# Transformer layer: chunked state-space scan, top-k masked attention and feed-forward block

A Trainium2 kernel in Tile, and a series of changes to it. Each change is traced through the code, then its result is given.

The kernel handles 512 tokens as NB = 4 blocks of 128 partitions, and most fp32 matmul operands are split into a high and a low float32r part so that `mm3` sums three products in PSUM. After the first norm it computes top-k index scores, then a state-space scan over G = 4 head groups whose `ssd_chain` runs through the four chunks, then attention and the feed-forward block. TensorE writes PSUM tiles of two tags, mm and ch, with 4 one-bank slots each; ScalarE and VectorE evacuate them, GpSimd works on SBUF only, and DMAs load weights and shift data between partitions. `weave` interleaves projection steps with the scan's chain in the order in which the code is traced. Dependencies on tiles, and the slots of each tag, order the engines; the code writes no semaphores.

## The inputs

The reference program's inputs, by name, type and shape:

~~~text
x: float32 [1, 512, 1024]
rel_bias: float32 [32, 16]
norm_mix: float32 [1, 1024]
w_in: float32 [1, 1024, 8936]
kv_norm: float32 [1, 128]
w_uk: float32 [1, 16, 64, 128]
w_uv: float32 [1, 16, 64, 128]
conv_ssm_w: float32 [1, 4, 3072]
conv_ssm_b: float32 [1, 3072]
dt_bias: float32 [1, 32]
a_log: float32 [1, 32]
d_skip: float32 [1, 32]
ssm_norm: float32 [1, 2048]
w_att_out: float32 [1, 1024, 1024]
w_ssm_out: float32 [1, 2048, 1024]
w_out: float32 [1, 1024, 1024]
norm_ffn: float32 [1, 1024]
w_ffn_up: float32 [1, 1024, 5632]
conv_ffn_w: float32 [1, 3, 5632]
conv_ffn_b: float32 [1, 5632]
w_ffn_down: float32 [1, 2816, 1024]
norm_final: float32 [1024]
~~~

## The kernel

This version passes the check below. Parts that the changes do not touch are left out, as marked.

~~~python
import math
from contextlib import ExitStack
import numpy as np
import concourse.bass as bass
import concourse.tile as tile
from concourse import mybir
F32 = mybir.dt.float32
R32 = mybir.dt.float32r
AF = mybir.ActivationFunctionType
OP = mybir.AluOpType
P = 128
S = 512
NB = S // P
D = 1024
KD = D // P
H = 16
HI = 8
G = 4
HG = 8
NF = 22
EPS = 1e-6
NEG = -1e30
BUCKETS = 32
MAXDIST = 128
UW = 383
SEG = (0, 128, 512, 896)
SEGW = 1408
_P = {}
# ... lines 29 to 33 left out
NPRM = _off
_C = {}
# ... lines 36 to 39 left out
NCST = _off
NKEEP = 384
def _body(ctx, tc, x, prm_d, cst_d, nfin_d, wI_d, wX_d, wSO_d, wQ_d, wG_d, wAO_d, wO_d, wUp_d, wDn_d,
# ... lines 43 to 45 left out
    PS = bass.MemoryType.PSUM
    const = enter(tc.tile_pool(name="const", bufs=1))
    big = enter(tc.tile_pool(name="big", bufs=1))
    wp = enter(tc.tile_pool(name="wp", bufs=3))
    dram = enter(tc.tile_pool(name="dram", bufs=1, space=bass.MemoryType.DRAM))
    pm = enter(tc.tile_pool(name="pm", bufs=4, space=PS))
    pc = enter(tc.tile_pool(name="pc", bufs=4, space=PS))
    def mmt(name):
        return pm.tile([P, 512], F32, tag="mm", name=name)
    def cht(name):
        return pc.tile([P, 512], F32, tag="ch", name=name)
    def f(t):
        return t.bitcast(F32)
    prm = const.tile([P, NPRM], F32, tag="prm", name="prm")
    cst = const.tile([P, NKEEP], F32, tag="cst", name="cst")
    def pv(n, a=0, b=None):
        o, w = _P[n]
        return prm[:, o + a:o + (w if b is None else b)]
    def cv(n):
        o, w = _C[n]
        return cst[:, o:o + w]
    ident = cv("ident")
    def split(hi, lo, src, lo_eng=None):
        nc.scalar.activation(hi, src, AF.Copy)
        (lo_eng or nc.vector).tensor_tensor(lo, src, f(hi), OP.subtract)
    wcnt = [0]
    def weight(src, w=1024):
        i = wcnt[0]
        wcnt[0] += 1
        raw = wp.tile([P, w], F32, tag="wr", name=f"wr{i}", bufs=2)
        nc.sync.dma_start(raw, src)
        hi = wp.tile([P, w], R32, tag="wh", name=f"wh{i}", bufs=3)
        lo = wp.tile([P, w], R32, tag="wl", name=f"wl{i}", bufs=3)
        split(hi, lo, raw, lo_eng=nc.gpsimd)
        return hi, lo
    def mm3(ps, terms):
        seq = [(a[0], b[0]) for a, b in terms] + [(a[0], b[1]) for a, b in terms] + [(a[1], b[0]) for a, b in terms]
        for i, (l, r) in enumerate(seq):
            nc.tensor.matmul(ps, l, r, start=(i == 0), stop=(i == len(seq) - 1))
    def rsqrt(dst, ss, scale, eps, n, pool):
        t = pool.tile([P, n], F32, tag="rsq", name="rsq")
        nc.vector.tensor_scalar(t, ss, scale, eps, OP.mult, OP.add)
        nc.gpsimd.tensor_tensor(dst, t, mhalf[:, :n], OP.pow)
    mhalf = const.tile([P, 8], F32, tag="mhalf", name="mhalf")
    nc.vector.memset(mhalf, -0.5)
    actT = [(big.tile([P, S], R32, tag=f"ah{k}", name=f"hTh{k}"), big.tile([P, S], R32, tag=f"al{k}", name=f"hTl{k}"))
            for k in range(KD)]
    def norm_T(xts, gname, dst, pool, sq, scl):
        for hf in range(2):
            alloc = mmt if hf == 0 else cht
            ps = [alloc(f"nT{gname}{hf}{i}").rearrange("p (k n) -> p k n", k=2) for i in range(KD // 2)]
            for bb in range(2):
                b = 2 * hf + bb
                xn = pool.tile([P, D], F32, tag="xn", name=f"xn{gname}{b}", bufs=4)
                ss = pool.tile([P, 1], F32, tag="nss", name=f"nss{gname}{b}", bufs=4)
                rs = pool.tile([P, 1], F32, tag="nrs", name=f"nrs{gname}{b}", bufs=4)
                if sq[b] == "v":
                    nc.vector.scalar_tensor_tensor(xn, xts[b], 1.0, xts[b], OP.mult, OP.mult, accum_out=ss)
                else:
                    nc.scalar.activation(xn, xts[b], AF.Square, accum_out=ss)
                rsqrt(rs, ss, 1.0 / D, EPS, 1, pool)
                if scl[b] == "a":
                    nc.scalar.activation(xn, xts[b], AF.Copy, scale=rs)
                else:
                    nc.vector.tensor_scalar(xn, xts[b], rs, None, OP.mult)
                for k in range(KD):
                    nc.tensor.transpose(ps[k // 2][:, k % 2, bb * P:(bb + 1) * P], xn[:, k * P:(k + 1) * P], ident)
            hs = slice(hf * 256, (hf + 1) * 256)
            for k in range(KD):
                g = pv(gname, k, k + 1)
                p_ = ps[k // 2][:, k % 2, :]
                nc.scalar.activation(dst[k][0][:, hs], p_, AF.Copy, scale=g)
                nc.vector.scalar_tensor_tensor(dst[k][1][:, hs], p_, g, f(dst[k][0][:, hs]), OP.mult, OP.subtract)
    def proj_half(ps, w, hf):
        hs = slice(hf * 256, (hf + 1) * 256)
        mm3(ps[:, hs], [((w[0][:, k * P:(k + 1) * P], w[1][:, k * P:(k + 1) * P]),
                         (actT[k][0][:, hs], actT[k][1][:, hs])) for k in range(KD)])
    def proj_T(ps, w):
        mm3(ps, [((w[0][:, k * P:(k + 1) * P], w[1][:, k * P:(k + 1) * P]), actT[k]) for k in range(KD)])
    mid_stack = ExitStack()
    mid = mid_stack.enter_context(tc.tile_pool(name="mid", bufs=1, side="right"))
    ckvT = (mid.tile([P, S], R32, tag="ckh", name="ckh"), mid.tile([P, S], R32, tag="ckl", name="ckl"))
    widx = const.tile([P, NB, HI], F32, tag="widx", name="widx")
    msk = mid.tile([P, SEGW], F32, tag="msk", name="msk")
    acD = dram.tile([P, P], F32, tag="acD", name="acD")
    uD = dram.tile([H, UW], F32, tag="uD", name="uD")
    skD = dram.tile([H, P, UW], F32, tag="skD", name="skD")
    ys2 = [big.tile([P, 2, S], F32, tag=f"ys{k}", name=f"ys{k}") for k in range(KD // 2)]
    yssm = [ys2[k // 2][:, k % 2, :] for k in range(KD)]
    yps = ExitStack()
    yp = yps.enter_context(tc.tile_pool(name="yp", bufs=1, side="right"))
    dtS = yp.tile([P, NB, 32], F32, tag="dtS", name="dtS")
    acS = yp.tile([P, NB, 32], F32, tag="acS", name="acS")
    expaq = yp.tile([P, NB, 32], F32, tag="expaq", name="expaq")
    dst8 = yp.tile([P, NB, 32], F32, tag="dst8", name="dst8")
    cdec = yp.tile([P, NB, 32], F32, tag="cdec", name="cdec")
    with tc.tile_pool(name="n1", bufs=2) as n1:
        cs1 = n1.tile([P, NCST - NKEEP], F32, tag="cs1", name="cs1", bufs=1)
        tri, ones, oh = cs1[:, 0:128], cs1[:, 128:256], cs1[:BUCKETS, 256:256 + UW]
        xts = [n1.tile([P, D], F32, tag="x", name=f"x{b}", bufs=4) for b in range(NB)]
        def load_x(b):
            nc.sync.dma_start(xts[b], x[b * P:(b + 1) * P, :])
        load_x(0)
        nc.sync.dma_start(cst, cst_d[:, :NKEEP])
        load_x(1)
        w0 = weight(wI_d[0])
        load_x(2)
        load_x(3)
        w1 = weight(wI_d[1])
        nc.sync.dma_start(prm, prm_d)
        nc.sync.dma_start(cs1, cst_d[:, NKEEP:])
        norm_T(xts, "gmix", actT, n1, "vava", "aavv")
        ps = mmt("pkidx")
        psc = mmt("pcr")
        for hf in range(2):
            proj_half(ps, w0, hf)
            proj_half(psc, w1, hf)
        KI = yp.tile([P, S], R32, tag="yTh0", name="KI")
        kl = n1.tile([P, S], R32, tag="kl", name="kIl", bufs=1)
        nc.scalar.activation(KI[0:64], ps[0:64], AF.Copy)
        nc.vector.tensor_tensor(kl[0:64], ps[0:64], f(KI[0:64]), OP.subtract)
        nc.sync.dma_start(f(KI[64:128]), f(kl[0:64]))
        sw = n1.tile([P, S], F32, tag="sw", name="sw", bufs=1)
        nc.scalar.activation(sw[64:104], ps[64:104], AF.Copy)
        pw = cht("pw")[:, :NB * 40].rearrange("p (a b) -> p a b", a=NB)
        for b in range(NB):
            nc.tensor.transpose(pw[:, b, :], sw[64:104, b * P:(b + 1) * P], ident[64:104, 64:104])
        nc.vector.tensor_copy(widx, pw[:, :, 0:8])
        nc.vector.tensor_tensor(dtS, pw[:, :, 8:40], pv("dtb").unsqueeze(1).to_broadcast([P, NB, 32]), OP.add)
        crT = n1.tile([P, S], F32, tag="crT", name="crT", bufs=1)
        nc.vector.tensor_copy(crT, psc)
        def latent():
            ckv = n1.tile([P, NB, 128], F32, tag="ckv", name="ckv", bufs=1)
            css = n1.tile([P, NB], F32, tag="css", name="css", bufs=1)
            crs = n1.tile([P, NB], F32, tag="crs", name="crs", bufs=1)
            junk = n1.tile([P, 128], F32, tag="junk", name="junk", bufs=1)
            pcs = cht("pcs").rearrange("p (a b) -> p a b", a=NB)
            for b in range(NB):
                nc.tensor.transpose(pcs[:, b, :], crT[:, b * P:(b + 1) * P], ident)
            for b in range(NB):
                nc.scalar.activation(junk, pcs[:, b, :], AF.Square, accum_out=css[:, b:b + 1])
            rsqrt(crs, css, 1.0 / 128, EPS, 4, n1)
            for b in range(NB):
                nc.vector.scalar_tensor_tensor(ckv[:, b, :], pcs[:, b, :], crs[:, b:b + 1], pv("kvg"), OP.mult, OP.mult)
            pk = cht("pckv")
            for b in range(NB):
                nc.tensor.transpose(pk[:, b * P:(b + 1) * P], ckv[:, b, :], ident)
            nc.scalar.activation(ckvT[0], pk, AF.Copy)
            nc.vector.tensor_tensor(ckvT[1], pk, f(ckvT[0]), OP.subtract)
        dx = dtS.rearrange("p a b -> p (a b)")
        e = n1.tile([P, 128], F32, tag="sp_e", name="sp_e", bufs=1)
        z = n1.tile([P, 128], F32, tag="sp_z", name="sp_z", bufs=1)
        z2 = n1.tile([P, 128], F32, tag="sp_z2", name="sp_z2", bufs=1)
        pl = n1.tile([P, 128], F32, tag="sp_p", name="sp_p", bufs=1)
        nc.vector.scalar_tensor_tensor(e, dx, -1.0, dx, OP.mult, OP.max)
        nc.scalar.activation(e, e, AF.Exp, scale=-1.0)
        nc.vector.tensor_scalar(z, e, 2.0, None, OP.add)
        nc.vector.reciprocal(z, z)
        nc.vector.tensor_tensor(z, z, e, OP.mult)
        nc.vector.tensor_tensor(z2, z, z, OP.mult)
        nc.vector.tensor_scalar(pl, z2, 1.0 / 15, None, OP.mult)
        for n in range(6, 0, -1):
            nc.vector.scalar_tensor_tensor(pl, pl, 1.0 / (2 * n + 1), z2, OP.add, OP.mult)
        nc.vector.scalar_tensor_tensor(pl, pl, 1.0, z, OP.add, OP.mult)
        nc.vector.tensor_scalar(dx, dx, 0.0, None, OP.max)
        nc.vector.scalar_tensor_tensor(dx, pl, 2.0, dx, OP.mult, OP.add)
        av = n1.tile([P, 32], F32, tag="av", name="av", bufs=1)
        nc.scalar.activation(av, pv("alog"), AF.Exp)
        adt = n1.tile([P, NB, 32], F32, tag="adt", name="adt", bufs=1)
        nc.vector.scalar_tensor_tensor(adt, dtS, -1.0, av.unsqueeze(1).to_broadcast([P, NB, 32]), OP.mult, OP.mult)
        adf = adt.rearrange("p a b -> p (a b)")
        pa = cht("pac")
        nc.tensor.matmul(pa[:, 0:128], tri, adf, start=True, stop=True)
        nc.tensor.matmul(pa[:, 128:256], adf, tri, start=True, stop=True)
        nc.tensor.matmul(pa[:, 256:384], ones, adf, start=True, stop=True)
        acT = n1.tile([P, 128], F32, tag="acT", name="acT", bufs=1)
        nc.vector.tensor_copy(acT, pa[:, 128:256])
        nc.sync.dma_start(acD, acT)
        acf = acS.rearrange("p a b -> p (a b)")
        nc.vector.tensor_copy(acf, pa[:, 0:128])
        d8 = dst8.rearrange("p a b -> p (a b)")
        nc.vector.tensor_tensor(d8, pa[:, 256:384], acf, OP.subtract)
        nc.vector.tensor_scalar(d8, d8, 0.0, None, OP.min)
        nc.scalar.activation(d8, d8, AF.Exp)
        nc.scalar.activation(cdec.rearrange("p a b -> p (a b)"), pa[:, 256:384], AF.Exp)
        ef = expaq.rearrange("p a b -> p (a b)")
        nc.scalar.activation(ef, acf, AF.Exp)
        latent()
        pu = cht("pu")
        nc.tensor.matmul(pu[:H, :UW], pv("relb")[:BUCKETS, :], oh, start=True, stop=True)
        us = n1.tile([H, UW], F32, tag="us", name="us", bufs=1)
# ... lines 237 to 240 left out
    sd = sds.enter_context(tc.tile_pool(name="sd", bufs=2))
    def dup_q(ps, name, tags, pool, scale, bufs):
        out = []
        for hh in range(2):
            r, o = slice(64 * hh, 64 * hh + 64), slice(64 - 64 * hh, 128 - 64 * hh)
            hi = pool.tile([P, S], R32, tag=tags[2 * hh], name=f"{name}h{hh}", bufs=bufs)
            lo = pool.tile([P, S], R32, tag=tags[2 * hh + 1], name=f"{name}l{hh}", bufs=bufs)
            nc.scalar.activation(hi[r], ps[r], AF.Copy, scale=scale)
            nc.vector.scalar_tensor_tensor(lo[r], ps[r], scale, f(hi[r]), OP.mult, OP.subtract)
            nc.sync.dma_start(f(hi[o]), f(hi[r]))
            nc.sync.dma_start(f(lo[o]), f(lo[r]))
            out.append((hi, lo))
        return out
    sc = [msk[:, SEG[i]:SEG[i] + (i + 1) * P] for i in range(NB)]
    for t in range(4):
        qw = weight(wI_d[2 + t])
        ps = mmt(f"pqidx{t}")
        proj_T(ps, qw)
        qI = dup_q(ps, f"qI{t}", ("xv0", "xv1", "Ch", "Cl"), sd, 1.0, 2)
        for hh in range(2):
            h = 2 * t + hh
            for i in range(1, NB):
                n = (i + 1) * P
                pl_ = cht(f"pix{h}_{i}")[:, :n]
                nc.tensor.matmul(pl_, qI[hh][0][:, i * P:(i + 1) * P], KI[:, :n], start=True, stop=False)
                nc.tensor.matmul(pl_, qI[hh][1][:, i * P:(i + 1) * P], KI[:, :n], start=False, stop=True)
                rl = sd.tile([P, S], F32, tag="dec", name=f"rl{h}_{i}", bufs=4)
                nc.scalar.activation(rl[:, :n], pl_, AF.Relu)
                w = widx[:, i, h:h + 1]
                if h == 0:
                    nc.vector.tensor_scalar(sc[i], rl[:, :n], w, None, OP.mult)
                else:
                    nc.vector.scalar_tensor_tensor(sc[i], rl[:, :n], w, sc[i], OP.mult, OP.add)
    def topk_steps():
        out = []
        for i in range(1, NB):
            n = (i + 1) * P
            m8 = const.tile([P, 8], F32, tag="m8", name=f"m8_{i}", bufs=2)
            def rnd(i=i, n=n, m8=m8, k=0):
                if k == 0:
                    nc.vector.tensor_tensor(sc[i][:, n - P:], sc[i][:, n - P:], cv("maskc"), OP.add)
                nc.vector.max(m8, sc[i])
                nc.vector.match_replace(sc[i], m8, sc[i], -3e38)
                if k == 15:
                    nc.vector.tensor_scalar(sc[i], sc[i], -2e38, NEG, OP.is_lt, OP.mult)
                    nc.vector.tensor_scalar(sc[i], sc[i], NEG, -1.0, OP.subtract, OP.mult)
            out += [lambda r=rnd, k=k: r(k=k) for k in range(16)]
        return out
    def weave(chain, fill):
        total = sum(w for w, _ in chain) or 1
        acc = done = 0
        for w, step in chain:
            step()
            acc += w
            want = int(len(fill) * acc / total + 1e-6)
            for k in range(done, want):
                fill[k]()
            done = want
        for k in range(done, len(fill)):
            fill[k]()
    def proj_steps(name, wsrc, after, parts=2):
        st = {}
        def seq():
            wh, wl = st["w"]
            for a, b in ((wh, 0), (wh, 1), (wl, 0)):
                for k in range(KD):
                    yield a[:, k * P:(k + 1) * P], actT[k][b]
        def part(j):
            def run():
                if j == 0:
                    st["w"] = weight(wsrc)
                    st["ps"] = mmt(name)
                    st["it"] = list(seq())
                for i in range(24 * j // parts, 24 * (j + 1) // parts):
                    nc.tensor.matmul(st["ps"], *st["it"][i], start=(i == 0), stop=(i == 23))
                if j == parts - 1:
                    after(st["ps"])
            return run
        return [part(j) for j in range(parts)]
    def xbc_fill(g, X):
        def conv(j):
            def after(ps):
                ti = 6 * g + j
                u = sd.tile([P, S], F32, tag="u", name=f"u{ti}", bufs=2)
                o = 4 * ti
                nc.scalar.activation(u, ps, AF.Identity, bias=pv("cb", ti, ti + 1), scale=pv("cw", o + 3, o + 4))
                for d in (1, 2, 3):
                    nc.vector.scalar_tensor_tensor(u[:, d:], ps[:, :S - d], pv("cw", o + 3 - d, o + 4 - d), u[:, d:],
                                                   OP.mult, OP.add)
                if j < 4:
                    v = sd.tile([P, S], F32, tag=f"xv{j}", name=f"xv{ti}", bufs=(2, 2, 1, 1)[j])
# ... lines 332 to 336 left out
                hi = sd.tile([P, S], R32, tag=nm + "h", name=f"{nm}h{g}", bufs=1 + (nm == "C"))
                lo = sd.tile([P, S], R32, tag=nm + "l", name=f"{nm}l{g}", bufs=1 + (nm == "C"))
                split(hi, lo, u)
                X[nm] = (hi, lo)
                if nm == "B":
                    X["Bu"] = u
            return after
        def btrans():
            pb = cht(f"pB{g}")
            for c in range(NB):
                nc.tensor.transpose(pb[:, c * P:(c + 1) * P], X["Bu"][:, c * P:(c + 1) * P], ident)
            BS = (sd.tile([P, S], R32, tag="BSh", name=f"BSh{g}"), sd.tile([P, S], R32, tag="BSl", name=f"BSl{g}"))
            nc.scalar.activation(BS[0], pb, AF.Copy)
            nc.vector.tensor_tensor(BS[1], pb, f(BS[0]), OP.subtract)
            X["BS"] = BS
        out = []
# ... lines 353 to 359 left out
    def z_fill(g, Z):
        st = {}
        def step(q4, b2):
            def run():
                if q4 == 0 and b2 == 0:
                    st["pz"] = [mmt(f"pz{g}_{b}") for b in range(NB)]
                if b2 == 0:
                    st["w"] = weight(wX_d[10 * g + 6 + q4])
                wh, wl = st["w"]
                for b in (2 * b2, 2 * b2 + 1):
# ... lines 370 to 377 left out
                    if q4 == 3:
                        t = sd.tile([P, S], F32, tag=f"zs{b}", name=f"zs{g}_{b}", bufs=1)
# ... lines 380 to 383 left out
    def so_fill(g, yT, parts=1):
        st = {}
        def step(d, j):
            def run():
                if d % 2 == 0 and j == 0:
                    st["w"] = weight(wSO_d[4 * g + d // 2])
                if j == 0:
                    st["ps"] = mmt(f"pso{g}_{d}")
                wh, wl = st["w"]
                ps = st["ps"]
# ... lines 394 to 399 left out
                if g == 0:
                    nc.scalar.activation(yssm[d], ps, AF.Copy)
                else:
                    nc.vector.tensor_tensor(yssm[d], yssm[d], ps, OP.add)
            return run
        return [step(d, j) for d in range(KD) for j in range(parts)]
    def ssd_chain(g, X, Z, uss):
        hs = slice(g * HG, (g + 1) * HG)
        st = {"M": {}, "X2": {}, "y": {}, "xw": {}}
        def bc(t, n, r=HG):
            return t.unsqueeze(2).to_broadcast([P, r, n])
        def prep_cb():
            B, C = X["B"], X["C"]
            pcb = cht(f"pcb{g}")
            for c in range(NB):
                cs = slice(c * P, (c + 1) * P)
                mm3(pcb[:, cs], [((B[0][:, cs], B[1][:, cs]), (C[0][:, cs], C[1][:, cs]))])
            cb = sd.tile([P, NB, P], F32, tag="cb", name=f"cb{g}", bufs=1)
            nc.vector.tensor_tensor(cb, pcb.rearrange("p (a b) -> p a b", a=NB),
                                    cv("cbm").unsqueeze(1).to_broadcast([P, NB, P]), OP.mult)
            st["cb"] = cb
        def prep_x(c):
            cs = slice(c * P, (c + 1) * P)
            px = cht(f"px{g}_{c}")
            for j in range(4):
                nc.tensor.transpose(px[:, j * P:(j + 1) * P], X[j][:, cs], ident)
            px3 = px.rearrange("p (r q) -> p r q", r=HG)
            xdt = sd.tile([P, HG, 64], F32, tag="xdt", name=f"xdt{g}_{c}", bufs=1)
            nc.vector.tensor_tensor(xdt, px3, bc(dtS[:, c, hs], 64), OP.mult)
            y = sd.tile([P, HG, 64], F32, tag="y", name=f"y{g}_{c}", bufs=4)
            nc.vector.tensor_tensor(y, px3, bc(pv("dsk")[:, hs], 64), OP.mult)
            st["y"][c] = y
            for half in range(2):
                X2 = sd.tile([P, 4, 2, 64], R32, tag="X2", name=f"X2{g}_{c}_{half}", bufs=4)
                xh = xdt[:, 4 * half:4 * half + 4, :]
                nc.scalar.activation(X2[:, :, 0, :], xh, AF.Copy)
                nc.vector.tensor_tensor(X2[:, :, 1, :], xh, f(X2[:, :, 0, :]), OP.subtract)
                st["X2"][c, half] = X2
            if c < NB - 1:
                xwh = sd.tile([P, S], R32, tag="xwh", name=f"xwh{g}_{c}", bufs=1)
                xwl = sd.tile([P, S], R32, tag="xwl", name=f"xwl{g}_{c}", bufs=1)
                nc.vector.tensor_tensor(xdt, xdt, bc(dst8[:, c, hs], 64), OP.mult)
                split(xwh, xwl, xdt.rearrange("p r q -> p (r q)"), lo_eng=nc.vector)
                st["xw"][c] = (xwh, xwl)
        def prep_M(c, half):
            r0 = g * HG + 4 * half
            dec = sd.tile([P, 4, P], F32, tag="dec", name=f"dec{g}_{c}_{half}", bufs=4)
            nc.sync.dma_start(dec, bass.AP(tensor=acD.tensor, offset=acD.offset + (c * 32 + r0) * P,
                                           ap=[[0, P], [1, 4 * P]]))
            cbb = st["cb"][:, c, :].unsqueeze(1).to_broadcast([P, 4, P])
            for r in range(4):
                nc.vector.tensor_scalar(dec[:, r, :], dec[:, r, :], acS[:, c, r0 + r:r0 + r + 1], 0.0,
                                        OP.subtract, OP.min)
            nc.scalar.activation(dec, dec, AF.Exp)
            nc.vector.tensor_tensor(dec, dec, cbb, OP.mult)
            Mh = sd.tile([P, 4, P], R32, tag="Mh", name=f"Mh{g}_{c}_{half}", bufs=3)
            Ml = sd.tile([P, 4, P], R32, tag="Ml", name=f"Ml{g}_{c}_{half}", bufs=3)
            split(Mh, Ml, dec, lo_eng=nc.vector)
            st["M"][c, half] = (Mh, Ml)
        def diag(c, half):
            Mh, Ml = st["M"][c, half]
            X2 = st["X2"][c, half]
            py = cht(f"py{g}_{c}_{half}").rearrange("p (r t q) -> p r t q", r=4, t=2)
            for rr in range(4):
                nc.tensor.matmul(py[:, rr], Mh[:, rr, :], X2[:, rr], start=True, stop=False)
                nc.tensor.matmul(py[:, rr, 1, :], Ml[:, rr, :], X2[:, rr, 0, :], start=False, stop=True)
            yh = st["y"][c][:, 4 * half:4 * half + 4, :]
            nc.vector.tensor_tensor(yh, yh, py[:, :, 0, :], OP.add)
            nc.vector.tensor_tensor(yh, yh, py[:, :, 1, :], OP.add)
        def off(c):
            cs = slice(c * P, (c + 1) * P)
            C = X["C"]
            po = cht(f"po{g}_{c}")
            mm3(po, [((C[0][:, cs], C[1][:, cs]), st["H"])])
            t1 = sd.tile([P, HG, 64], F32, tag="xdt", name=f"t1{g}_{c}", bufs=1)
            nc.vector.tensor_tensor(t1, po.rearrange("p (r q) -> p r q", r=HG), bc(expaq[:, c, hs], 64), OP.mult)
            nc.gpsimd.tensor_tensor(st["y"][c], st["y"][c], t1, OP.add)
        def state(c):
            cs = slice(c * P, (c + 1) * P)
            BS = X["BS"]
            pst = cht(f"pst{g}_{c}")
            mm3(pst, [((BS[0][:, cs], BS[1][:, cs]), st["xw"][c])])
            p3 = pst.rearrange("p (r q) -> p r q", r=HG)
            if c == 0:
                st["Hs"] = sd.tile([P, HG, 64], F32, tag="Hs", name=f"Hs{g}", bufs=1)
                nc.vector.tensor_copy(st["Hs"], p3)
            else:
                nc.gpsimd.tensor_tensor(st["Hs"], st["Hs"], bc(cdec[:, c, hs], 64), OP.mult)
                nc.vector.tensor_tensor(st["Hs"], st["Hs"], p3, OP.add)
            Hh = sd.tile([P, S], R32, tag="Hh", name=f"Hh{g}_{c}", bufs=1)
            Hl = sd.tile([P, S], R32, tag="Hl", name=f"Hl{g}_{c}", bufs=1)
            split(Hh, Hl, st["Hs"].rearrange("p r q -> p (r q)"), lo_eng=nc.vector)
            st["H"] = (Hh, Hl)
        def gate(c):
            yf = st["y"][c].rearrange("p r q -> p (r q)")
            nc.vector.tensor_tensor(Z[c], yf, Z[c], OP.mult)
            nc.scalar.activation(yf, Z[c], AF.Square, accum_out=uss[:, c:c + 1])
        def steps(k):
            c, half = k // 2, k % 2
            out = []
            if half == 0 and c > 0:
                out.append((1, lambda: off(c)))
            out.append((2, lambda: diag(c, half)))
            if half == 0 and c < NB - 1:
                out.append((1, lambda: state(c)))
            if half == 0 and c > 0:
                out.append((0, lambda: gate(c - 1)))
            if k + 3 < 2 * NB:
                out.append((0, lambda: prep_M((k + 3) // 2, (k + 3) % 2)))
            if half == 0 and c < NB - 1:
                out.append((1.5, lambda: prep_x(c + 1)))
            return out
        ch = [(1, prep_cb), (0, lambda: prep_M(0, 0)), (1.5, lambda: prep_x(0)), (0, lambda: prep_M(0, 1)),
# ... lines 513 to 516 left out
    def finish(g, Z, uss, yT):
        def norm():
            urs = const.tile([P, NB], F32, tag="urs", name=f"urs{g}", bufs=2)
            rsqrt(urs, uss, 1.0 / 512, EPS, 4, const)
            for c in range(NB):
                nc.scalar.activation(Z[c], Z[c], AF.Copy, scale=urs[:, c:c + 1])
        def trans():
            for j in range(4):
                pt = cht(f"pyT{g}_{j}")
                for c in range(NB):
                    nc.tensor.transpose(pt[:, c * P:(c + 1) * P], Z[c][:, j * P:(j + 1) * P], ident)
                gv = pv("gss", 4 * g + j, 4 * g + j + 1)
                hi = yp.tile([P, S], R32, tag=f"yTh{j}", name=f"yTh{g}_{j}")
                lo = yp.tile([P, S], R32, tag=f"yTl{j}", name=f"yTl{g}_{j}")
                nc.scalar.activation(hi, pt, AF.Copy, scale=gv)
                nc.vector.scalar_tensor_tensor(lo, pt, gv, f(hi), OP.mult, OP.subtract)
                yT.append((hi, lo))
        return norm, trans
    X = {}
# ... lines 536 to 540 left out
    for g in range(G):
        Z, Xn = {}, {}
        uss = const.tile([P, NB], F32, tag="uss", name=f"uss{g}", bufs=2)
# ... lines 544 to 550 left out
        if prev is not None:
            chain.insert(3, (1.5, prev[1]))
            so = so_fill(g - 1, prev[2], 2)
        xf = xbc_fill(g + 1, Xn) if g < G - 1 else []
        rest = sorted([((i + 0.8) / len(so), s_) for i, s_ in enumerate(so)]
                      + [((i + 0.3) / len(xf), s_) for i, s_ in enumerate(xf)], key=lambda t: t[0])
        weave(chain, zf[2:] + [t[1] for t in rest])
        yT = []
        prev = finish(g, Z, uss, yT) + (yT,)
        X = Xn
# ... lines 561 to 567 left out
    def open_att():
        yps.close()
        ao = ao_stack.enter_context(tc.tile_pool(name="ao", bufs=1, side="right"))
        for k in range(KD):
            attT.append((ao.tile([P, S], R32, tag=f"ath{k}", name=f"ath{k}"),
                         ao.tile([P, S], R32, tag=f"atl{k}", name=f"atl{k}")))
    wkv = []
    def load_kv():
        for i, nm in enumerate(("uk", "uv")):
            raw = wp.tile([P, 1024], F32, tag="wr", name="wr" + nm, bufs=2)
            nc.sync.dma_start(raw, wkv_d[i])
            hi = ap_.tile([P, 1024], R32, tag=nm + "h", name=nm + "h", bufs=1)
            lo = ap_.tile([P, 1024], R32, tag=nm + "l", name=nm + "l", bufs=1)
            split(hi, lo, raw, lo_eng=nc.gpsimd)
            wkv.append((hi, lo))
    qTs, kTs, Vs, prs, PTs = {}, {}, {}, {}, {}
    KOF = (0, 512, 1024, 896)
    def v_step(qd):
        def run():
            V = ap_.tile([P, NB, 4, P], R32, tag="V", name=f"V{qd}", bufs=1)
            V4 = V.rearrange("p b (m t) q -> p (b m) (t q)", t=2)
            qs = slice(qd * 256, (qd + 1) * 256)
            for b2 in range(2):
                ps = cht(f"pV{qd}_{b2}").rearrange("p (a n) -> p a n", a=2)
                for bb in range(2):
                    bs = slice((2 * b2 + bb) * P, (2 * b2 + bb + 1) * P)
# ... lines 594 to 597 left out
                nc.scalar.activation(vh, ps4, AF.Copy)
                nc.vector.tensor_tensor(v4[:, :, 64:192].rearrange("p m (t q) -> p m t q", t=2), ps4, f(vh), OP.subtract)
            Vs[qd] = V
        return run
    def q_steps(p):
        def after(ps):
            qTs[p] = dup_q(ps, f"qT{p}", ("qh0", "ql0", "qh1", "ql1"), ap_, 0.125, 2)
        def k_step():
            ps = mmt(f"pk{p}")
            ks = slice(p * P, (p + 1) * P)
            mm3(ps, [((wkv[0][0][:, ks], wkv[0][1][:, ks]), ckvT)])
            kl = ap_.tile([P, S], R32, tag="tmp", name=f"kl{p}", bufs=1)
            kTs[p] = []
            for hh in range(2):
                r, o = slice(64 * hh, 64 * hh + 64), slice(64 - 64 * hh, 128 - 64 * hh)
                kt = ap_.tile([P, S], R32, tag=f"kT{hh}", name=f"kT{p}_{hh}")
                nc.scalar.activation(kt[r], ps[r], AF.Copy)
                nc.vector.tensor_tensor(kl[r], ps[r], f(kt[r]), OP.subtract)
                nc.sync.dma_start(f(kt[o]), f(kl[r]))
                kTs[p].append(kt)
        return proj_steps(f"pq{p}", wQ_d[p], after, 4) + [k_step]
    def gs_steps(p):
        def after(ps):
            tg = ap_.tile([P, S], F32, tag="tmp", name=f"tgs{p}", bufs=1)
            nc.scalar.activation(tg, ps, AF.Tanh, scale=0.5)
            nc.vector.scalar_tensor_tensor(yssm[p], tg, 1.0, yssm[p], OP.add, OP.mult)
        return proj_steps(f"pgs{p}", wG_d[8 + p], after, 4)
    def logits(h):
# ... lines 626 to 628 left out
        T = ap_.tile([P, 256], F32, tag="T", name=f"T{h}")
        nc.sync.dma_start(T, bass.AP(tensor=skD.tensor, offset=skD.offset + h * P * UW + 127,
                                     ap=[[UW - 1, P], [1, 256]]))
        bm = ap_.tile([P, SEGW], F32, tag="bm", name=f"bm{h}", bufs=1)
# ... lines 633 to 641 left out
        pr = ap_.tile([P, SEGW], F32, tag="pr", name=f"pr{h}")
        mx = ap_.tile([P, NB], F32, tag="mx", name=f"mx{h}")
        sm = ap_.tile([P, NB], F32, tag="sm", name=f"sm{h}")
        def lg(i):
            o, n = SEG[i], (i + 1) * P
            pl_ = cht(f"pl{h}_{i}")[:, :n]
            nc.tensor.matmul(pl_, qh[:, i * P:(i + 1) * P], kt[:, :n], start=True, stop=False)
            nc.tensor.matmul(pl_, ql[:, i * P:(i + 1) * P], kt[:, :n], start=False, stop=True)
            nc.vector.tensor_tensor_reduce(pr[:, o:o + n], pl_, bm[:, o:o + n], 1.0, -3e38, OP.add, OP.max,
                                           mx[:, i:i + 1])
        def soft():
            nc.vector.tensor_scalar(mx, mx, -1.0, None, OP.mult)
            for i in range(NB):
                o, n = SEG[i], (i + 1) * P
                nc.scalar.activation(pr[:, o:o + n], pr[:, o:o + n], AF.Exp, bias=mx[:, i:i + 1],
                                     accum_out=sm[:, i:i + 1])
            nc.vector.reciprocal(sm, sm)
            for i in range(NB):
                o, n = SEG[i], (i + 1) * P
                nc.vector.tensor_scalar(pr[:, o:o + n], pr[:, o:o + n], sm[:, i:i + 1], None, OP.mult)
            prs[h] = pr
        return [lambda i=i: lg(i) for i in range(NB)] + [soft]
    def ptrans(h):
        pr = prs[h]
        PT = (ap_.tile([P, 1280], R32, tag="PTh", name=f"PTh{h}", bufs=1),
              ap_.tile([P, 1280], R32, tag="PTl", name=f"PTl{h}", bufs=1))
        PTs[h] = PT
        def one(bk, kbs):
            pt = cht(f"pPT{h}_{bk}")
            w = 0
            for kb in kbs:
                for i in range(kb, NB):
                    nc.tensor.transpose(pt[:, w:w + P], pr[:, SEG[i] + kb * P:SEG[i] + (kb + 1) * P], ident)
                    w += P
            o = KOF[kbs[0]]
            nc.scalar.activation(PT[0][:, o:o + w], pt[:, :w], AF.Copy)
            nc.vector.tensor_tensor(PT[1][:, o:o + w], pt[:, :w], f(PT[0][:, o:o + w]), OP.subtract)
        return [lambda a=a: one(*a) for a in enumerate(((0,), (1, 3), (2,)))]
    crs = {}
    def pav_(h):
        p, hh = h // 2, h % 2
        r, o_ = slice(64 * hh, 64 * hh + 64), slice(64 - 64 * hh, 128 - 64 * hh)
        V, PT = Vs[p // 2], PTs[h]
# ... lines 685 to 691 left out
        if hh == 0:
            crs[p] = ap_.tile([P, S], F32, tag="cr", name=f"cr{p}", bufs=1)
# ... lines 694 to 696 left out
    def att_split(p):
        hi, lo = attT[p]
        s_ = crs[p]
        eng = nc.vector if p >= 6 else nc.gpsimd
        eng.tensor_tensor(s_, s_, f(lo), OP.add)
        split(hi, lo, s_, lo_eng=eng)
    sds.close()
    at = ExitStack()
    ap_ = at.enter_context(tc.tile_pool(name="at", bufs=2))
# ... lines 706 to 751 left out
    nx = nxs.enter_context(tc.tile_pool(name="nx", bufs=1, side="right"))
    mps = ExitStack()
    mp = mps.enter_context(tc.tile_pool(name="mp", bufs=1))
    mg = []
    for d in range(KD):
        ps = mmt(f"pga{d}")
        proj_T(ps, weight(wG_d[d]))
        tg = mp.tile([P, S], F32, tag="tg", name=f"tga{d}", bufs=2)
# ... lines 760 to 765 left out
        hi = mp.tile([P, S], R32, tag=f"mh{d}", name=f"mh{d}", bufs=1)
        lo = mp.tile([P, S], R32, tag=f"ml{d}", name=f"ml{d}", bufs=1)
        split(hi, lo, tg)
        mg.append((hi, lo))
    x1 = [big.tile([P, D], F32, tag=f"ys{b}", name=f"x1{b}") for b in range(NB)]
# ... lines 771 to 773 left out
    def wout(k, b, w):
        bs = slice(b * P, (b + 1) * P)
        for hf in range(2):
            ws = slice(hf * 512, (hf + 1) * 512)
            for i, (l, r) in enumerate(((mg[k][0], w[0]), (mg[k][0], w[1]), (mg[k][1], w[0]))):
                nc.tensor.matmul(po8[b][hf], l[:, bs], r[:, ws], start=(k == 0 and i == 0),
                                 stop=(k == KD - 1 and i == 2))
# ... lines 781 to 796 left out
    with tc.tile_pool(name="ff", bufs=2) as ff:
        aT = []
        for j in range(NF):
# ... lines 800 to 806 left out
            for s in range(2):
# ... lines 808 to 811 left out
                u = ff.tile([P, S], F32, tag=f"fu{s}", name=f"fu{t}")
# ... lines 813 to 820 left out
            hi = ff.tile([P, S], R32, tag=f"fh{j}", name=f"fh{j}", bufs=1)
            lo = ff.tile([P, S], R32, tag=f"fl{j}", name=f"fl{j}", bufs=1)
# ... lines 823 to 825 left out
        LAST = 3
        held = []
        def down(k, b, w, hf):
            bs = slice(b * P, (b + 1) * P)
            ws = slice(hf * 512, (hf + 1) * 512)
            for i, (l, r) in enumerate(((aT[k][0], w[0]), (aT[k][0], w[1]), (aT[k][1], w[0]))):
                nc.tensor.matmul(po8[b][hf], l[:, bs], r[:, ws], start=(k == 0 and i == 0),
                                 stop=(k == NF - 1 and i == 2))
# ... lines 834 to 839 left out
        nfin = ff.tile([P, D], F32, tag="nfin", name="nfin", bufs=1)
        nc.sync.dma_start(nfin, nfin_d)
        def last(b, ss):
            rs = ff.tile([P, 1], F32, tag="nrs", name=f"frs{b}")
            nc.vector.tensor_tensor(ss[:, 0:1], ss[:, 0:1], ss[:, 1:2], OP.add)
            rsqrt(rs, ss[:, 0:1], 1.0 / D, EPS, 1, ff)
            nc.scalar.activation(x1[b][:, :512], x1[b][:, :512], AF.Copy, scale=rs)
            nc.scalar.dma_start(out[b * P:(b + 1) * P, :512], x1[b][:, :512])
            nc.vector.scalar_tensor_tensor(x1[b][:, 512:], x1[b][:, 512:], rs, nfin[:, 512:], OP.mult, OP.mult)
            nc.sync.dma_start(out[b * P:(b + 1) * P, 512:], x1[b][:, 512:])
        for b in range(NB):
            ss = ff.tile([P, 2], F32, tag="nss", name=f"fss{b}", bufs=3)
            xn = ff.tile([P, D], F32, tag="xn", name=f"fxn{b}", bufs=1)
# ... lines 853 to 861 left out
def _bucket(dist):
    n = np.maximum(dist, 0)
    me = BUCKETS // 2
    large = me + (np.log(np.maximum(n, 1).astype(np.float32) / me) / np.float32(math.log(MAXDIST / me))
                  * (BUCKETS - me)).astype(np.int32)
    return np.where(n < me, n, np.minimum(large, BUCKETS - 1))
# ... lines 868 to 870 left out
    def put(n, v):
        o, w = _C[n]
        c[:v.shape[0], o:o + w] = v
# ... lines 874 to 880 left out
def _coltile(w):
    k, n = w.shape
    return np.ascontiguousarray(w.reshape(k // P, P, n // P, P).transpose(2, 1, 0, 3)).reshape(n // P, P, k)
def _pack(inp):
    L = {k: np.asarray(v) for k, v in inp.items()}
# ... lines 886 to 888 left out
    def rep(v):
        return np.tile(v[None, :], (P, 1))
    def cols(v):
        return v.reshape(-1, P).T
# ... lines 893 to 898 left out
    def put(n, v):
        a, b = _P[n]
        prm[:v.shape[0], a:a + b] = v
# ... lines 902 to 930 left out
def _build(arrays):
    import concourse.bacc as bacc
    nc = bacc.Bacc("TRN2", target_bir_lowering=False, num_devices=1)
    args = [nc.dram_tensor(n, a.shape, mybir.dt.from_np(a.dtype), kind="ExternalInput").ap()
            for n, a in arrays.items()]
    args.append(nc.dram_tensor("out_0_dram", (S, D), F32, kind="ExternalOutput").ap())
    with tile.TileContext(nc) as tc:
        with ExitStack() as ctx:
            _body(ctx, tc, *args)
    return nc
def kernel(**inputs):
    from concourse.bass_utils import run_bass_kernel_spmd
    arrays = _pack(inputs)
    nc = _build(arrays)
    r = run_bass_kernel_spmd(nc, [arrays], core_ids=[0])
    return r.results[0]["out_0_dram"].reshape(1, S, D)
~~~

## The check

Each version is built for the chip and then run in the instruction-level simulator with its race detector on. The run must end, and the outputs must be finite and agree with the reference within bounds. A version can fail by a data race (a PSUM bank conflict among them), a semaphore race, a deadlock, NaN or inf, wrong values, a read of memory that it has not written, or a refusal by the build. The simulator fills memory that was never written with NaN and refuses most reads of bytes that still belong to an earlier tile. Tile gives a tile its slot at its first write; tiles of one tag take their slots in the order in which the code first writes them, while other ready work may be reordered; a deadlock over slots is found when the kernel is built.

## Change 1, to the kernel above

~~~diff
--- before.py
+++ after.py
@@ -424,22 +424,21 @@
             for j in range(4):
                 nc.tensor.transpose(px[:, j * P:(j + 1) * P], X[j][:, cs], ident)
             px3 = px.rearrange("p (r q) -> p r q", r=HG)
-            xdt = sd.tile([P, HG, 64], F32, tag="xdt", name=f"xdt{g}_{c}", bufs=1)
-            nc.vector.tensor_tensor(xdt, px3, bc(dtS[:, c, hs], 64), OP.mult)
             y = sd.tile([P, HG, 64], F32, tag="y", name=f"y{g}_{c}", bufs=4)
             nc.vector.tensor_tensor(y, px3, bc(pv("dsk")[:, hs], 64), OP.mult)
             st["y"][c] = y
+            nc.vector.tensor_tensor(px3, px3, bc(dtS[:, c, hs], 64), OP.mult)
             for half in range(2):
                 X2 = sd.tile([P, 4, 2, 64], R32, tag="X2", name=f"X2{g}_{c}_{half}", bufs=4)
-                xh = xdt[:, 4 * half:4 * half + 4, :]
+                xh = px3[:, 4 * half:4 * half + 4, :]
                 nc.scalar.activation(X2[:, :, 0, :], xh, AF.Copy)
                 nc.vector.tensor_tensor(X2[:, :, 1, :], xh, f(X2[:, :, 0, :]), OP.subtract)
                 st["X2"][c, half] = X2
             if c < NB - 1:
                 xwh = sd.tile([P, S], R32, tag="xwh", name=f"xwh{g}_{c}", bufs=1)
                 xwl = sd.tile([P, S], R32, tag="xwl", name=f"xwl{g}_{c}", bufs=1)
-                nc.vector.tensor_tensor(xdt, xdt, bc(dst8[:, c, hs], 64), OP.mult)
-                split(xwh, xwl, xdt.rearrange("p r q -> p (r q)"), lo_eng=nc.vector)
+                nc.vector.tensor_tensor(px3, px3, bc(dst8[:, c, hs], 64), OP.mult)
+                split(xwh, xwl, px)
                 st["xw"][c] = (xwh, xwl)
         def prep_M(c, half):
             r0 = g * HG + 4 * half
~~~

prep_x stops using an xdt tile: it multiplies px3 by dtS and later by dst8 in place in PSUM, and builds X2, xwh and xwl from there. Two things are to be checked: whether y and X2 each read px3 at the right stage of its in-place scaling, and whether px can hold its ch slot until the last split without blocking the other ch tiles.

The four transposes fill `px`, 512 fp32 columns or one bank. In code order, `y` reads px3, px3 is multiplied by `dtS`, both X2 tiles read it, and for c < 3 it is multiplied by `dst8` and read by `split(xwh, xwl, px)`. All are tracked accesses of one tile, so ScalarE's X2 copies finish before the second scaling. `y` gets the raw values, X2 one factor, xwh and xwl both.

Every VectorE instruction here has one PSUM input, the limit in the Trainium skill, "PSUM — Partial Sum Buffer". Without `lo_eng`, `split` uses nc.vector, so GpSimd never touches PSUM.

The tag ch has 4 slots. While holding one, `px` needs slots for y, X2, xwh and xwl. The tag y has 4 slots, one per chunk, so it waits on readers in the group before. `steps` traces `state(c)` before `prep_x(c + 1)`, so the reader of the single xwh and xwl comes earlier. X2 of c + 1 takes the slots of c - 1, whose diag calls stand at k = 2c - 2 and 2c - 1. Those use ch tiles first written before `px`, so no circle closes.

Verdict: it passes the check.

Result: the version passed the check.

## Change 2, to the kernel above

~~~diff
--- before.py
+++ after.py
@@ -464,8 +464,14 @@
                 nc.tensor.matmul(py[:, rr], Mh[:, rr, :], X2[:, rr], start=True, stop=False)
                 nc.tensor.matmul(py[:, rr, 1, :], Ml[:, rr, :], X2[:, rr, 0, :], start=False, stop=True)
             yh = st["y"][c][:, 4 * half:4 * half + 4, :]
-            nc.vector.tensor_tensor(yh, yh, py[:, :, 0, :], OP.add)
+            if c == 0:
+                nc.vector.tensor_tensor(yh, yh, py[:, :, 0, :], OP.add)
+                nc.vector.tensor_tensor(yh, yh, py[:, :, 1, :], OP.add)
+                return
             nc.vector.tensor_tensor(yh, yh, py[:, :, 1, :], OP.add)
+            nc.vector.tensor_tensor(py[:, :, 0, :], py[:, :, 0, :], yh, OP.add)
+            zh = Z[c][:, 256 * half:256 * half + 256].rearrange("p (r q) -> p r q", r=4)
+            nc.vector.tensor_tensor(zh, py[:, :, 0, :], zh, OP.mult)
         def off(c):
             cs = slice(c * P, (c + 1) * P)
             C = X["C"]
@@ -480,15 +486,14 @@
             pst = cht(f"pst{g}_{c}")
             mm3(pst, [((BS[0][:, cs], BS[1][:, cs]), st["xw"][c])])
             p3 = pst.rearrange("p (r q) -> p r q", r=HG)
-            if c == 0:
-                st["Hs"] = sd.tile([P, HG, 64], F32, tag="Hs", name=f"Hs{g}", bufs=1)
-                nc.vector.tensor_copy(st["Hs"], p3)
-            else:
-                nc.gpsimd.tensor_tensor(st["Hs"], st["Hs"], bc(cdec[:, c, hs], 64), OP.mult)
-                nc.vector.tensor_tensor(st["Hs"], st["Hs"], p3, OP.add)
+            if c > 0:
+                nc.vector.tensor_tensor(p3, p3, st["Hs"], OP.add)
             Hh = sd.tile([P, S], R32, tag="Hh", name=f"Hh{g}_{c}", bufs=1)
             Hl = sd.tile([P, S], R32, tag="Hl", name=f"Hl{g}_{c}", bufs=1)
-            split(Hh, Hl, st["Hs"].rearrange("p r q -> p (r q)"), lo_eng=nc.vector)
+            split(Hh, Hl, pst)
+            if c < NB - 2:
+                st["Hs"] = sd.tile([P, HG, 64], F32, tag="Hs", name=f"Hs{g}_{c}", bufs=1)
+                nc.vector.tensor_tensor(st["Hs"], p3, bc(cdec[:, c + 1, hs], 64), OP.mult)
             st["H"] = (Hh, Hl)
         def gate(c):
             yf = st["y"][c].rearrange("p r q -> p (r q)")
~~~

For c > 0, diag now sums y into py and multiplies Z[c] by it, and state sums in PSUM, storing Hs already scaled by the next chunk's cdec. Two things are to be checked: whether state gives Hh and Hl the same recurrence for every chunk, and whether diag and gate together multiply Z[c] by the full y exactly once.

At c = 0 `pst` is the chunk's own state; Hh and Hl are split from it, and Hs becomes p3 times `cdec[:, 1, hs]`. At c = 1 p3 gains Hs, is split, and the next Hs is p3 times `cdec[:, 2, hs]`. At c = 2 p3 gains that, and nothing is stored because no state(3) follows. The earlier lines scaled Hs by `cdec[:, c, hs]` and then added p3, which is the same recurrence.

For c > 0 `diag` adds `py[:, :, 1, :]` to y, adds y to `py[:, :, 0, :]`, and multiplies the matching 256 columns of Z[c] by the sum. After both halves Z[c] is z times the full y.

`gate` is untouched: `nc.vector.tensor_tensor(Z[c], yf, Z[c], OP.mult)` multiplies again, by a y that lacks the `py[:, :, 0, :]` part. `steps` calls gate(1) and gate(2), and the end of the chain gate(3), after both diag halves of their chunks, so rows 128 to 511 hold z times two factors. Chunk 0 returns early and is multiplied once. The accumulated squares in `uss` are of the wrong product too.

Verdict: it gives wrong values.

Result: the version gave wrong values.

~~~text
output 0 (1, 512, 1024): relative error 4.539e-01 (under 2e-2 is asked for); farthest at (0, 350, 442): 0.15182411670684814 for 2.9703805446624756
~~~

## Change 3, on top of change 1

~~~diff
--- before.py
+++ after.py
@@ -424,6 +424,8 @@
             for j in range(4):
                 nc.tensor.transpose(px[:, j * P:(j + 1) * P], X[j][:, cs], ident)
             px3 = px.rearrange("p (r q) -> p r q", r=HG)
+            xdt = sd.tile([P, HG, 64], F32, tag="xdt", name=f"xdt{g}_{c}", bufs=1)
+            nc.vector.tensor_tensor(xdt, px3, bc(dtS[:, c, hs], 64), OP.mult)
             y = sd.tile([P, HG, 64], F32, tag="y", name=f"y{g}_{c}", bufs=4)
             nc.vector.tensor_tensor(y, px3, bc(pv("dsk")[:, hs], 64), OP.mult)
             st["y"][c] = y
@@ -446,14 +448,15 @@
             nc.sync.dma_start(dec, bass.AP(tensor=acD.tensor, offset=acD.offset + (c * 32 + r0) * P,
                                            ap=[[0, P], [1, 4 * P]]))
             cbb = st["cb"][:, c, :].unsqueeze(1).to_broadcast([P, 4, P])
+            pd = cht(f"pd{g}_{c}_{half}").rearrange("p (r q) -> p r q", r=4)
             for r in range(4):
-                nc.vector.tensor_scalar(dec[:, r, :], dec[:, r, :], acS[:, c, r0 + r:r0 + r + 1], 0.0,
+                nc.vector.tensor_scalar(pd[:, r, :], dec[:, r, :], acS[:, c, r0 + r:r0 + r + 1], 0.0,
                                         OP.subtract, OP.min)
-            nc.scalar.activation(dec, dec, AF.Exp)
-            nc.vector.tensor_tensor(dec, dec, cbb, OP.mult)
+            nc.scalar.activation(pd, pd, AF.Exp)
+            nc.vector.tensor_tensor(pd, pd, cbb, OP.mult)
             Mh = sd.tile([P, 4, P], R32, tag="Mh", name=f"Mh{g}_{c}_{half}", bufs=3)
             Ml = sd.tile([P, 4, P], R32, tag="Ml", name=f"Ml{g}_{c}_{half}", bufs=3)
-            split(Mh, Ml, dec, lo_eng=nc.vector)
+            split(Mh, Ml, pd)
             st["M"][c, half] = (Mh, Ml)
         def diag(c, half):
             Mh, Ml = st["M"][c, half]
~~~

prep_x again writes an xdt tile beside the in-place scaling of px3, and prep_M moves its subtraction, Exp, mask and split into a new PSUM tile pd. Two things are to be checked: whether X2, xwh and xwl still receive px3 scaled by dtS exactly once, and whether each pd can take and release a ch slot without a deadlock among the tiles of that tag.

`xdt` is written from raw px3 and `dtS`, and no later line of `prep_x` reads it. `y` then reads px3 still raw, one in-place line multiplies px3 by `dtS`, X2 reads it, `dst8` multiplies it, and `split(xwh, xwl, px)` follows. Each of X2, xwh and xwl carries `dtS` once. The one slot of tag xdt is shared with t1; off(c) and its GpSimd reader are traced before `prep_x(c + 1)`, so that slot frees.

`pd` takes one of 4 ch slots. VectorE and ScalarE write it as fp32, each instruction reads at most one PSUM operand, and `split` without `lo_eng` keeps GpSimd away.

While held, `pd` needs `dec` from its DMA, `cb` from `prep_cb`, which heads the chain, and one of 3 slots each for Mh and Ml. `steps(k)` traces `prep_M` for k + 3 after the diag of k, and that diag reads the Mh and Ml whose slots are taken. Its `py` was first written before `pd`. The subtraction into Ml then ends `pd`, so every wait points backwards.

Verdict: it passes the check.

Result: the version passed the check.

## Change 4, on top of change 3

~~~diff
--- before.py
+++ after.py
@@ -429,10 +429,9 @@
             y = sd.tile([P, HG, 64], F32, tag="y", name=f"y{g}_{c}", bufs=4)
             nc.vector.tensor_tensor(y, px3, bc(pv("dsk")[:, hs], 64), OP.mult)
             st["y"][c] = y
-            nc.vector.tensor_tensor(px3, px3, bc(dtS[:, c, hs], 64), OP.mult)
             for half in range(2):
                 X2 = sd.tile([P, 4, 2, 64], R32, tag="X2", name=f"X2{g}_{c}_{half}", bufs=4)
-                xh = px3[:, 4 * half:4 * half + 4, :]
+                xh = xdt[:, 4 * half:4 * half + 4, :]
                 nc.scalar.activation(X2[:, :, 0, :], xh, AF.Copy)
                 nc.vector.tensor_tensor(X2[:, :, 1, :], xh, f(X2[:, :, 0, :]), OP.subtract)
                 st["X2"][c, half] = X2
~~~

prep_x drops the in-place multiplication of px3 by dtS and builds X2 from xdt, while the dst8 multiplication and the split into xwh and xwl stay on px3. Two things are to be checked: whether xdt keeps its single slot until both halves of X2 have read it, and whether xwh and xwl hold the inputs scaled by both dtS and dst8.

`xdt` has bufs=1 and is written once, from raw px3 and `dtS`. In each half ScalarE copies from it and VectorE subtracts from it. The next tile of the tag, t1 in `off` or the next `xdt`, gets the slot only after all these accessors are done. X2 therefore holds x·dt in two parts, and `diag` is right.

px3 is written by the transposes and read for `xdt` and `y`. The only line that put `dtS` into px3 is the one the diff removes. For c < NB - 1 the next write is `nc.vector.tensor_tensor(px3, px3, bc(dst8[:, c, hs], 64), OP.mult)`, and `split(xwh, xwl, px)` reads the result. xwh plus xwl is x·dst8, without dt.

`state(c)` multiplies BS with that pair, so Hs, Hh and Hl sum every token without its own softplus step dt. `off(c + 1)` adds C times this state to `y`. Chunk 0 has no `off` and stays right; from row 128 on `y` mixes a correct diagonal term with a wrongly weighted carried state, which one scale per row in `finish` cannot undo.

Verdict: it gives wrong values.

Result: the version gave wrong values.

~~~text
output 0 (1, 512, 1024): relative error 8.965e-01 (under 2e-2 is asked for); farthest at (0, 211, 545): -2.3314294815063477 for 2.8051280975341797
~~~
